# A change to a kernel

A Trainium2 kernel in Tile. Each change is traced through the code before it is run; then its result is given, and at the end why.

## The inputs

From the reference program:

~~~python
D_MODEL = 1024
BATCH = 1
SEQ = 256
DEPTH = 2
CHUNK = 64
Q_BLOCK = 128
EPS = 1e-6
GLA_HEADS = 4
GLA_DK = 64
GLA_DV = 128
GLA_RANK = 16
GLA_TAU = 16.0
DSA_HEADS = 4
DSA_HD = 128
IDX_HEADS = 8
IDX_HD = 64
TOPK_MAX = 256
DIFF_HEADS = 4
DIFF_HD = 64
BR_W = 512
N_BRANCH = 3
SIZES = [
    GLA_HEADS * GLA_DK, GLA_HEADS * GLA_DK, GLA_HEADS * GLA_DV, GLA_RANK, BR_W,
    DSA_HEADS * DSA_HD, DSA_HEADS * DSA_HD, DSA_HEADS * DSA_HD,
    IDX_HEADS * IDX_HD, IDX_HD, IDX_HEADS, BR_W,
    DIFF_HEADS * 2 * DIFF_HD, DIFF_HEADS * 2 * DIFF_HD, DIFF_HEADS * 2 * DIFF_HD, BR_W,
    N_BRANCH * D_MODEL,
]
N_IN = int(sum(SIZES))
SPLIT_AT = [int(s) for s in np.cumsum(SIZES)[:-1]]
kernel_name = "hybrid_gla_dsa_diff_chunk_causal"
F32 = jnp.float32
_drawn_inputs = setup_inputs
def setup_inputs(seed: int = 0) -> dict:
    key = jax.random.key(seed)
    ks = jax.random.split(key, 16)
    nrm = jax.random.normal
    L = DEPTH
    return {
        "x": nrm(ks[0], (BATCH, SEQ, D_MODEL), F32),
        "norm_g": 1.0 + 0.02 * nrm(ks[1], (L, D_MODEL), F32),
        "w_in": nrm(ks[2], (L, D_MODEL, N_IN), F32) * D_MODEL ** -0.5,
        "gla_wa2": nrm(ks[3], (L, GLA_RANK, GLA_HEADS * GLA_DK), F32) * GLA_RANK ** -0.5,
        "gla_ba": 1.0 + 0.1 * nrm(ks[4], (L, GLA_HEADS * GLA_DK), F32),
        "gla_norm_g": 1.0 + 0.02 * nrm(ks[5], (L, GLA_DV), F32),
        "dsa_qn_g": 1.0 + 0.02 * nrm(ks[6], (L, DSA_HD), F32),
        "dsa_kn_g": 1.0 + 0.02 * nrm(ks[7], (L, DSA_HD), F32),
        "diff_qn_g": 1.0 + 0.02 * nrm(ks[8], (L, DIFF_HD), F32),
        "diff_kn_g": 1.0 + 0.02 * nrm(ks[9], (L, DIFF_HD), F32),
        "diff_lq1": 0.1 * nrm(ks[10], (L, DIFF_HD), F32),
        "diff_lk1": 0.1 * nrm(ks[11], (L, DIFF_HD), F32),
        "diff_lq2": 0.1 * nrm(ks[12], (L, DIFF_HD), F32),
        "diff_lk2": 0.1 * nrm(ks[13], (L, DIFF_HD), F32),
        "w_br": nrm(ks[14], (L, N_BRANCH, BR_W, D_MODEL), F32) * BR_W ** -0.5,
        "w_out": nrm(ks[15], (L, D_MODEL, D_MODEL), F32) * D_MODEL ** -0.5,
    }
def setup_inputs(seed=0):
    import zlib
    import numpy as np
    out = dict(_drawn_inputs(seed))
    spreads = {}
    factors = {'gla_norm_g': 5.429,
     'dsa_qn_g': 8.0,
     'dsa_kn_g': 8.0,
     'diff_qn_g': 6.161,
     'diff_kn_g': 6.248,
     'diff_lq1': 3.288,
     'diff_lk1': 4.727,
     'diff_lq2': 8.0,
     'diff_lk2': 8.0}
    for name, (base, spread) in spreads.items():
        noise = np.random.default_rng([zlib.crc32(name.encode()), seed]).standard_normal(out[name].shape)
        drawn = base * np.exp(spread * noise) if base else spread * noise
        out[name] = __import__('jax').numpy.asarray(drawn.astype(out[name].dtype))
    for name, factor in factors.items():
        out[name] = (out[name] * factor).astype(out[name].dtype)
    return out
~~~

## The kernel

This version passes the check below.

~~~python
import math
from contextlib import ExitStack
import concourse.bass as bass
import concourse.tile as tile
from concourse import mybir
from concourse._compat import with_exitstack
F32 = mybir.dt.float32
F32R = mybir.dt.float32r
BF16 = mybir.dt.bfloat16
AF = mybir.ActivationFunctionType
OP = mybir.AluOpType
AX = mybir.AxisListType.X
PSUM = bass.MemoryType.PSUM
L, T, D, BR = 2, 256, 1024, 512
NB = 3
P = 128
NOSYNC = mybir.DependencyInfo(mybir.DependencyClass.NoSync, mybir.DependencyReason.DATA)
CH = 512
KD8 = D // P
EPS = 1e-6
SMALL = 104
TOPK = 64
HALVES = ((slice(0, 64), slice(64, 128)), (slice(64, 128), slice(0, 64)))
NEG = -1e30
MASKED = -3.0e38
TAKEN = -3.4028234e38
COL = dict(gq=0, gk=256, gv=512, ga=1024, gz=1040, bq=1552, bk=2064, bv=2576, iq=3088, ik=3600,
           iw=3664, bz=3672, cq=4184, ck=4696, cv=5208, cz=5720, gate=6232)
ORDER = ["bq", "cq", "ck", "gate2", "cz", "bk", "cv", "gq", "iq", "bv", "gv", "gz", "bz", "gate0", "gate3",
         "gate4", "br0", "gate5", "gate1", "br1", "out00", "out10", "out01", "out11"]
BRANCHES = (0, 2, 1)
UNIT, NUNIT = {}, 0
for _c in ORDER:
    UNIT[_c] = NUNIT
    NUNIT += 2 * NB if _c.startswith("br") else 2 if _c.startswith("out") else 4
def columns(*widths):
    at, res = 0, {}
    for name, w in widths:
        res[name] = (at, at + w)
        at += w
    return res, at
PK, NPK = columns(("ind", 2), ("qg", L), ("kg", L), ("dqg", L), ("dkg", L), ("glag", L * P))
PT, NPT = columns(("m0", P), ("m1", P), ("lam", L * 4 * 64))
HOLD = 3
MERGE_WAIT = 4
WARM = 10
AHEAD1 = 2
FIRST = 1
Y = dict(sm0=0, qk0=1, qk=3, dsa0=6, dec0=8, diff0=1, gla0=0, att0=3, top=1, blog=2, bpT=11, by=6, clog=4,
         cpT=2, cy=2, za=17, q2=5, st=27, go=9)
BUFS = dict(w2=6, kp=25, w4=6, ev=2, raw=5, wt=6, ahead=21)
@with_exitstack
def trunk(ctx: ExitStack, tc: tile.TileContext, x_in, units, wsmall, eye, pack, ptmp, wa2b, out):
    nc = tc.nc
    V, A, G, TE = nc.vector, nc.scalar, nc.gpsimd, nc.tensor
    cp = ctx.enter_context(tc.tile_pool(name="cp", bufs=1))
    wp = ctx.enter_context(tc.tile_pool(name="wp", bufs=1))
    sp = ctx.enter_context(tc.tile_pool(name="sp", bufs=1))
    pp = ctx.enter_context(tc.tile_pool(name="pp", bufs=4, space=PSUM))
    cnt = [0]
    def nm(s):
        cnt[0] += 1
        return f"{s}_{cnt[0]}"
    def w2(shape, dt=F32, n="w2"):
        return sp.tile(shape, dt, tag="w2", bufs=BUFS["w2"], name=nm(n))
    def ev(shape, dt=F32, n="ev"):
        return sp.tile(shape, dt, tag="ev", bufs=BUFS["ev"], name=nm(n))
    def kp(shape, dt=F32, n="kp"):
        return sp.tile(shape, dt, tag="kp", bufs=BUFS["kp"], name=nm(n))
    def w4(shape, dt=F32, n="w4"):
        return sp.tile(shape, dt, tag="w4", bufs=BUFS["w4"], name=nm(n))
    def tiny(w, n="t"):
        return sp.tile([P, w], F32, tag="tiny", bufs=24, name=nm(n))
    def pj(shape, n="pj"):
        return pp.tile(shape, F32, tag="pj", bufs=4, name=nm(n))
    def at(shape, n="at"):
        return pp.tile(shape, F32, tag="at", bufs=4, name=nm(n))
    x = cp.tile([P, 2, D], F32, name="x")
    HV = [slice(h * 512, h * 512 + 512) for h in range(2)]
    def xload(t):
        for h in HV:
            nc.sync.dma_start(x[:, t, h], x_in[t * P:(t + 1) * P, h])
    eyeg = cp.tile([P, P + L * KD8], F32, name="eyeg")
    ident, gT = eyeg[:, :P], eyeg[:, P:]
    half = cp.tile([P, 16], F32, name="half")
    warm = cp.tile([P, 16], F32, name="warm")
    pk = cp.tile([P, NPK], F32, name="pk")
    wah = cp.tile([P, L, 256], F32R, name="wah")
    wal = cp.tile([P, L, 256], F32R, name="wal")
    def pkc(name, a=0, b=None):
        s, e = PK[name]
        return pk[:, s + a:(e if b is None else s + b)]
    def ptc(pt, name, a=0, b=None):
        s, e = PT[name]
        return pt[:, s + a:(e if b is None else s + b)]
    class Stream:
        def __init__(self):
            self.made, self.splits, self.after = [], [], {}
        def hold(self, j, evac):
            if j < len(self.splits):
                for a, b in zip(self.splits[j], evac):
                    tc.add_manual_dep(a.ins, b.ins.name, NOSYNC, reason="order")
            else:
                self.after[j] = evac
        def need(self, i, ahead=None):
            ahead = BUFS["ahead"] if ahead is None else ahead
            while len(self.made) < min(L * NUNIT, i + 1 + ahead):
                j = len(self.made)
                raw = wp.tile([P, 1024], F32, tag="raw", bufs=BUFS["raw"], name=nm("raw"))
                nc.sync.dma_start(raw, units[j])
                hi = wp.tile([P, 1024], F32R, tag="whi", bufs=BUFS["wt"], name=nm("whi"))
                lo = wp.tile([P, 1024], F32R, tag="wlo", bufs=BUFS["wt"], name=nm("wlo"))
                self.splits.append((A.activation(hi, raw, AF.Copy), V.tensor_sub(lo, raw, hi.bitcast(F32))))
                if j in self.after:
                    self.hold(j, self.after[j])
                self.made.append((hi.rearrange("p (k n) -> p k n", k=2), lo.rearrange("p (k n) -> p k n", k=2)))
            return self.made[i]
    ws = Stream()
    class Flow:
        def __init__(self):
            self.tasks, self.done = [], set()
        def start(self, gen, wait, need=()):
            self.tasks.append([wait, set(need), gen])
        def pump(self):
            for task in list(self.tasks):
                if not task[1] <= self.done:
                    continue
                if task[0] > 0:
                    task[0] -= 1
                    continue
                try:
                    task[0] = next(task[2]) - 1
                except StopIteration:
                    self.tasks.remove(task)
        def until(self, marks):
            while not marks <= self.done:
                self.pump()
    flow = Flow()
    def mm3(ps, lh, ll, rh, rl, first, last):
        TE.matmul(ps, lh, rh, start=first, stop=False)
        TE.matmul(ps, lh, rl, start=False, stop=False)
        TE.matmul(ps, ll, rh, start=False, stop=last)
    def rstd(ss, n, dim):
        v, r = tiny(n, "v"), tiny(n, "r")
        G.tensor_scalar(v, ss, 1.0 / dim, EPS, op0=OP.mult, op1=OP.add)
        G.tensor_tensor(r, v, half[:, :n], op=OP.pow)
        return r
    def split(ps, shape, n, mk=None):
        mk = mk or w2
        hi, lo = mk(shape, F32R, n + "h"), mk(shape, F32R, n + "l")
        A.activation(hi, ps, AF.Copy)
        V.tensor_sub(lo, ps, hi.bitcast(F32))
        return hi, lo
    hTh = cp.tile([P, KD8, T], F32R, name="hTh")
    hTl = cp.tile([P, KD8, T], F32R, name="hTl")
    ss = [cp.tile([P, 2], F32, name=f"ss{t}") for t in range(2)]
    def sumsq(t, hf):
        junk = w2([P, 512], BF16, "junk")
        A.activation(junk, x[:, t, HV[hf]], AF.Square, scale=1.0 / math.sqrt(D), accum_out=ss[t][:, hf:hf + 1])
    def norm_in(l, t):
        v, r = tiny(1, "v"), tiny(1, "r")
        V.scalar_tensor_tensor(v, ss[t][:, 0:1], EPS, ss[t][:, 1:2], op0=OP.add, op1=OP.add)
        G.tensor_tensor(r, v, half[:, :1], op=OP.pow)
        tt = slice(t * P, t * P + P)
        for hf in range(2):
            h = w2([P, 512], F32, "h")
            V.tensor_scalar_mul(h, x[:, t, HV[hf]], r)
            ps = at([P, 4, P], "hps")
            for j in range(4):
                TE.transpose(ps[:, j], h[:, j * P:(j + 1) * P], ident)
            for j in range(4):
                k = 4 * hf + j
                g = gT[:, l * KD8 + k:l * KD8 + k + 1]
                e = (A.activation(hTh[:, k, tt], ps[:, j], AF.Copy, scale=g),
                     V.scalar_tensor_tensor(hTl[:, k, tt], ps[:, j], g, hTh[:, k, tt].bitcast(F32),
                                            op0=OP.mult, op1=OP.subtract))
        if t == 0:
            ws.hold(l * NUNIT + HOLD, e)
    def project(jobs):
        for ps, lhs, u, r, nk, ts in jobs:
            for i in r:
                wh, wl = ws.need(u + i)
                for kk in range(2):
                    k = 2 * i + kk
                    for t in ts:
                        mm3(ps[t], *lhs(k, t), wh[:, kk], wl[:, kk], k == 0, k == nk - 1)
                    flow.pump()
    def hT(k, t):
        return hTh[:, k, t * P:(t + 1) * P], hTl[:, k, t * P:(t + 1) * P]
    def accs(c):
        return [pj([P, CH], c) for _ in range(2)]
    def proj(c, base, nu=4, lhs=hT, u=None):
        ps = accs(c)
        project([(ps, lhs, base + UNIT[c] if u is None else u, range(nu), 2 * nu, (0, 1))])
        return ps
    def proj_first(base):
        p0, p1 = accs(ORDER[0]), accs(ORDER[1])
        u0, u1 = base + UNIT[ORDER[0]], base + UNIT[ORDER[1]]
        project([(p0, hT, u0, range(4), KD8, (0,)), (p1, hT, u1, range(AHEAD1), KD8, (0,)),
                 (p0, hT, u0, range(4), KD8, (1,))])
        yield p0
        project([(p1, hT, u1, range(AHEAD1), KD8, (1,)), (p1, hT, u1, range(AHEAD1, 4), KD8, (0, 1))])
        yield p1
    def headnorm(ps, nh, dh):
        sq = ev([P, CH], F32, "sq")
        A.activation(sq, ps, AF.Square)
        ss = tiny(nh, "ss")
        V.tensor_reduce(ss, sq.rearrange("p (h d) -> p h d", h=nh), axis=AX, op=OP.add)
        r = rstd(ss, nh, dh)
        n = ev([P, CH], F32, "qn")
        V.tensor_tensor(n.rearrange("p (h d) -> p h d", h=nh), ps.rearrange("p (h d) -> p h d", h=nh),
                        r.unsqueeze(2).to_broadcast([P, nh, dh]), op=OP.mult)
        return n
    def transposed(n):
        ps = at([P, 4, P], "qkT")
        for b in range(4):
            TE.transpose(ps[:, b], n[:, b * P:(b + 1) * P], ident)
        return ps
    def qkT(n, gain, hi, lo):
        ps = transposed(n)
        A.activation(hi, ps, AF.Copy, scale=gain)
        V.scalar_tensor_tensor(lo, ps, gain, hi.bitcast(F32), op0=OP.mult, op1=OP.subtract)
    def silu2(ps, n):
        th = ev([P, CH], F32, "th")
        A.activation(th, ps, AF.Tanh, scale=0.5)
        o = kp([P, CH], F32, n)
        V.scalar_tensor_tensor(o, th, 1.0, ps, op0=OP.add, op1=OP.mult)
        return o
    def yT(y):
        ps = at([P, 4, P], "yT")
        for b in range(4):
            TE.transpose(ps[:, b], y[:, b * P:(b + 1) * P], ident)
        return [[a[:, k] for k in range(4)] for a in split(ps, [P, 4, P], "yT", kp)]
    m01 = cp.tile([P, 2, P], F32R, name="m01")
    negi = cp.tile([P, P], BF16, name="negi")
    rowsb = cp.tile([P, P], BF16, name="rowsb")
    colsb = cp.tile([P, T], BF16, name="colsb")
    gains = cp.tile([P, 2 * L], F32, name="gains")
    nlam = cp.tile([P, L], F32, name="nlam")
    def constants():
        nc.sync.dma_start(pk, pack)
        pt = w4([P, NPT], F32, "pt")
        nc.sync.dma_start(pt, ptmp)
        wa = w2([P, L, 256], F32, "wa")
        nc.sync.dma_start(wa, wa2b)
        A.activation(wah, wa, AF.Copy)
        V.tensor_sub(wal, wa, wah.bitcast(F32))
        A.activation(m01[:, 0], ptc(pt, "m0"), AF.Copy)
        A.activation(m01[:, 1], ptc(pt, "m1"), AF.Copy)
        A.activation(negi, ident, AF.Copy, scale=NEG)
        G.memset(rowsb[:, :64], 1.0)
        G.memset(rowsb[:, 64:], 0.0)
        G.memset(colsb[:, :T - 64], 0.0)
        G.memset(colsb[:, T - 64:], NEG)
        V.tensor_scalar_mul(gains[:, :L], pkc("qg"), 1.0 / math.sqrt(128.0))
        V.tensor_scalar_mul(gains[:, L:], pkc("dqg"), 0.125)
        for l in range(L):
            li = 0.8 - 0.6 * math.exp(-0.3 * l)
            e = tiny(2, "lame")
            for i in range(2):
                pr = sp.tile([P, 64], F32, tag="lamp", bufs=2, name=nm("lamp"))
                s = tiny(1, "lams")
                V.tensor_mul(pr, ptc(pt, "lam", (l * 4 + 2 * i) * 64, (l * 4 + 2 * i + 1) * 64),
                             ptc(pt, "lam", (l * 4 + 2 * i + 1) * 64, (l * 4 + 2 * i + 2) * 64))
                V.tensor_reduce(s, pr, axis=AX, op=OP.add)
                A.activation(e[:, i:i + 1], s, AF.Exp)
            d = tiny(1, "lamd")
            V.tensor_sub(d, e[:, 1:2], e[:, 0:1])
            V.tensor_scalar_add(nlam[:, l:l + 1], d, -li)
    idle = w2([P, CH], BF16, "idle")
    V.memset(idle, 0.0)
    ps = pj([P, CH], "idle")
    for _ in range(WARM):
        TE.matmul(ps, idle[:, :P], idle, start=True, stop=True)
    G.memset(half, -0.5)
    A.activation(warm, half, AF.Tanh)
    xload(0)
    nc.sync.dma_start(eyeg, eye)
    for t in range(2):
        for h in range(2):
            sumsq(t, h)
        norm_in(0, t)
        if t == 0:
            ws.need(FIRST, 0)
            xload(1)
    for l in range(L):
        base = l * NUNIT
        li = 0.8 - 0.6 * math.exp(-0.3 * l)
        yTs = {}
        wsh = wp.tile([P, KD8 * SMALL], F32R, tag="wsh", bufs=1, name=nm("wsh"))
        wsl = wp.tile([P, KD8 * SMALL], F32R, tag="wsl", bufs=1, name=nm("wsl"))
        wsh3 = wsh.rearrange("p (k n) -> p k n", k=KD8)
        wsl3 = wsl.rearrange("p (k n) -> p k n", k=KD8)
        bqT = [(kp([P, 4, P], F32R, "bqh"), kp([P, 4, P], F32R, "bql")) for _ in range(2)]
        bkT = (w4([P, 4, T], F32R, "bkh"), w4([P, 4, T], F32R, "bkl"))
        tts = [slice(t * P, t * P + P) for t in range(2)]
        def cq_task(mark, ps, dst):
            n = headnorm(ps, 8, 64)
            yield Y["qk"]
            ps, gain = transposed(n), gains[:, L + l:L + l + 1]
            for c, (own, other) in enumerate(HALVES):
                A.activation(dst[c][own], ps[own], AF.Copy, scale=gain[own])
            for c, (own, other) in enumerate(HALVES):
                V.scalar_tensor_tensor(dst[c][other], ps[own], gain[own], dst[c][own].bitcast(F32),
                                       op0=OP.mult, op1=OP.subtract)
            flow.done.add(mark)
        def ck_task(mark, ps, tt):
            n = headnorm(ps, 8, 64)
            yield Y["qk"]
            ps, gain = transposed(n), pkc("dkg", l, l + 1)
            for c, (own, other) in enumerate(HALVES):
                A.activation(ckT[c][own, :, tt], ps[own], AF.Copy, scale=gain[own])
                V.scalar_tensor_tensor(ckT[2 + c][own, :, tt], ps[own], gain[own], ckT[c][own, :, tt].bitcast(F32),
                                       op0=OP.mult, op1=OP.subtract)
                A.activation(ckT[c][other, :, tt], ps[own], AF.Copy, scale=gain[own])
            flow.done.add(mark)
        def qk_task(mark, ps, nh, dh, gain, hi, lo):
            n = headnorm(ps, nh, dh)
            yield Y["qk"]
            qkT(n, gain, hi, lo)
            flow.done.add(mark)
        smT = (sp.tile([P, T], F32R, tag="smh", bufs=1, name=nm("smh")),
               sp.tile([P, T], F32R, tag="sml", bufs=1, name=nm("sml")))
        ikT = (sp.tile([P, T], F32R, tag="ikh", bufs=1, name=nm("ikh")),
               sp.tile([P, T], F32R, tag="ikl", bufs=1, name=nm("ikl")))
        iws = sp.tile([P, 2, 8], F32, tag="iws", bufs=2, name=nm("iws"))
        def load_small():
            wsr = w4([P, KD8 * SMALL], F32, "wsr")
            nc.sync.dma_start(wsr, wsmall[l])
            A.activation(wsh, wsr, AF.Copy)
            V.tensor_sub(wsl, wsr, wsh.bitcast(F32))
        def small_task():
            G.memset(smT[0][96:P].bitcast(F32), 1.0)
            G.memset(smT[1][96:P].bitcast(F32), 0.0)
            ps = at([SMALL, T], "small")
            for k in range(KD8):
                mm3(ps, wsh3[:, k], wsl3[:, k], hTh[:, k], hTl[:, k], k == 0, k == KD8 - 1)
            sm = w2([P, T], F32, "sm")
            A.activation(sm[:SMALL], ps, AF.Copy)
            A.activation(ikT[0][0:64], ps[0:64], AF.Copy)
            A.activation(ikT[0][64:P], ps[0:64], AF.Copy)
            V.tensor_sub(ikT[1][0:64], ps[0:64], ikT[0][0:64].bitcast(F32))
            A.activation(ikT[1][64:P], ikT[1][0:64].bitcast(F32), AF.Copy)
            A.activation(smT[0][:SMALL], ps, AF.Copy)
            V.tensor_sub(smT[1][:SMALL], ps, smT[0][:SMALL].bitcast(F32))
            yield 3
            tp = at([P, 2, SMALL], "iw")
            for t in range(2):
                TE.transpose(tp[:, t], sm[:SMALL, tts[t]], ident[:SMALL, :SMALL])
            V.tensor_scalar_mul(iws, tp[:, :, 96:104], 0.125 / math.sqrt(8.0))
            flow.done.add("iw")
        def project_T(c):
            for bp in range(2):
                ps = pj([P, 2, T], c)
                for j in range(2):
                    cb = slice((2 * bp + j) * P, (2 * bp + j + 1) * P)
                    for k in range(KD8):
                        wh, wl = ws.need(base + UNIT[c] + k // 2)
                        mm3(ps[:, j], wh[:, k % 2, cb], wl[:, k % 2, cb], hTh[:, k], hTl[:, k], k == 0, k == KD8 - 1)
                        if k % 4 == 3:
                            flow.pump()
                yield ps
        def split_iq(ps):
            even, odd = w2([P, 2, T], F32R, "iqe"), w2([P, 2, T], F32R, "iqo")
            A.activation(even[0:64], ps[0:64], AF.Copy)
            A.activation(odd[64:P], ps[64:P], AF.Copy)
            V.tensor_sub(even[64:P], ps[0:64], even[0:64].bitcast(F32))
            V.tensor_sub(odd[0:64], ps[64:P], odd[64:P].bitcast(F32))
            return even, odd
        def dsa_index(t):
            S = (t + 1) * P
            acc = sp.tile([P, T], F32, tag="acc", bufs=2, name=nm("acc"))
            first = True
            per = CH // S
            for half_ in range(2):
                for b0 in range(0, 4, per):
                    ps = at([P, per, S], "dots")
                    for j in range(per):
                        b = b0 + j
                        q = iqT[b // 2][half_]
                        TE.matmul(ps[:, j], q[:, b % 2, tts[t]], ikT[0][:, :S], start=True, stop=False)
                        TE.matmul(ps[:, j], q[:, b % 2, tts[t]], ikT[1][:, :S], start=False, stop=True)
                    rl = w2([P, per, S], F32, "relu")
                    A.activation(rl, ps, AF.Relu)
                    for j in range(per):
                        h = 2 * (b0 + j) + half_
                        w = iws[:, t, h:h + 1]
                        if first:
                            V.tensor_scalar(acc[:, :S], rl[:, j], w, 0.0, op0=OP.mult, op1=OP.add)
                        else:
                            V.scalar_tensor_tensor(acc[:, :S], rl[:, j], w, acc[:, :S], op0=OP.mult, op1=OP.add)
                        first = False
                    yield 1
            G.memset(acc[0:64, S - 64:S], MASKED)
            work = sp.tile([P, T], F32, tag="work", bufs=2, name=nm("work"))
            src = acc
            for r in range(TOPK // 8):
                m8 = tiny(8, "m8")
                V.max(m8, src[:, :S])
                V.match_replace(work[:, :S], m8, src[:, :S], TAKEN)
                src = work
                yield Y["top"]
            ns = sp.tile([P, T], BF16, tag="ns", bufs=2, name=nm("ns"))
            nf = sp.tile([P, T], BF16, tag="nf", bufs=1, name=nm("nf"))
            V.tensor_tensor(ns[:, :S], work[:, :S], acc[:, :S], op=OP.is_equal)
            V.tensor_scalar(nf[:, :S], acc[:, :S], 0.0, 0.0, op0=OP.mult, op1=OP.not_equal)
            V.tensor_max(ns[:, :S], ns[:, :S], nf[:, :S])
            G.memset(ns[0:64, S - 64:S], 1.0)
            notsel[t] = ns
        def softmax_rows(ps, j, S, p, negm, sums, i):
            A.activation(p, ps[:, j], AF.Exp, bias=negm[:, i:i + 1], accum_out=sums[:, i:i + 1])
        def av(pT, vs, t):
            o = at([P, 4, P], "av")
            for h in range(4):
                hs = slice(h * P, h * P + P)
                for s in range(t + 1):
                    mm3(o[:, h], *pT[h][s], vs[s][0][:, hs], vs[s][1][:, hs], s == 0, s == t)
            return o
        def transposed_probs(pt, h0, per, t, pT):
            ps = at([P, per, t + 1, P], "pT")
            for j in range(per):
                for s in range(t + 1):
                    TE.transpose(ps[:, j, s], pt[:, j, s * P:(s + 1) * P], ident)
            hi, lo = split(ps, [P, per, t + 1, P], "pT")
            for j in range(per):
                pT[h0 + j] = [(hi[:, j, s], lo[:, j, s]) for s in range(t + 1)]
        def dsa_attend(t):
            S = (t + 1) * P
            per = CH // S
            sums, negm = tiny(4, "sums"), tiny(4, "negm")
            pT, prob = {}, {}
            for h0 in range(0, 4, per):
                ps = at([P, per, S], "blog")
                TE.matmul(ps, negi, notsel[t][:, :S].unsqueeze(1).to_broadcast([P, per, S]), start=True, stop=False)
                for j in range(per):
                    mm3(ps[:, j], bqT[t][0][:, h0 + j], bqT[t][1][:, h0 + j], bkT[0][:, h0 + j, :S],
                        bkT[1][:, h0 + j, :S], False, j == per - 1)
                V.tensor_reduce(negm[:, h0:h0 + per], ps, axis=AX, op=OP.max, negate=True)
                prob[h0] = w2([P, per, S], F32, "bp")
                for j in range(per):
                    softmax_rows(ps, j, S, prob[h0][:, j], negm, sums, h0 + j)
                yield 1
            rs = tiny(4, "rs")
            V.reciprocal(rs, sums)
            for h in range(4):
                p = prob[h // per * per][:, h % per]
                V.tensor_scalar_mul(p, p, rs[:, h:h + 1])
            yield Y["blog"]
            for h0 in range(0, 4, per):
                ps = at([P, per, t + 1, P], "pT")
                for j in range(per):
                    for s in range(t + 1):
                        TE.transpose(ps[:, j, s], prob[h0][:, j, s * P:(s + 1) * P], ident)
                hh = slice(h0, h0 + per)
                for s in range(t + 1):
                    hi, lo = (a[:, hh, tts[t]] if s == 0 else a[:, hh] for a in bpT[s])
                    A.activation(hi, ps[:, :, s], AF.Copy)
                    V.tensor_sub(lo, ps[:, :, s], hi.bitcast(F32))
                yield 1
            flow.done.add(f"bp{t}")
        def dsa_out():
            his, los = [], []
            for hp in range(2):
                o = at([P, 2, T], "av")
                for j in range(2):
                    h = 2 * hp + j
                    hs = slice(h * P, h * P + P)
                    v = [(a[:, hs] for a in val["bv"][s]) for s in range(2)]
                    mm3(o[:, j], *v[0], *(a[:, h] for a in bpT[0]), True, False)
                    mm3(o[:, j, P:], *v[1], *(a[:, h] for a in bpT[1]), False, True)
                y = w2([P, CH], F32, "yb")
                V.scalar_tensor_tensor(y, o.rearrange("p j t -> p (j t)"), 0.5, val["bz"][hp], op0=OP.mult, op1=OP.mult)
                hi, lo = split(y, [P, CH], "yb", kp)
                his.append(hi.rearrange("p (j t) -> p j t", j=2))
                los.append(lo.rearrange("p (j t) -> p j t", j=2))
                yield 1
            for t in range(2):
                yTs[1, t] = [[a[h // 2][:, h % 2, tts[t]] for h in range(4)] for a in (his, los)]
                flow.done.add(f"y1{t}")
        def dsa_task():
            flow.start(dsa_out(), Y["by"], {"bp0", "bp1", "bv", "bz"})
            yield from dsa_index(0)
            flow.start(dsa_attend(0), Y["att0"], {"bq0", "bk0"})
            yield from dsa_index(1)
            flow.start(dsa_attend(1), Y["att0"], {"bq1", "bk0", "bk1"})
        def diff_task(t):
            S = (t + 1) * P
            per = CH // S
            sums, negm = tiny(8, "sums"), tiny(8, "negm")
            ratio, c1 = tiny(4, "ratio"), tiny(4, "c1")
            pT, prob = {}, {}
            for h0 in range(0, 4, per):
                for c in range(2):
                    i0 = c * 4 + h0
                    ps = at([P, per, S], "clog")
                    TE.matmul(ps, rowsb, colsb[:, T - S:].unsqueeze(1).to_broadcast([P, per, S]),
                              start=True, stop=False)
                    for j in range(per):
                        h = h0 + j
                        q = cqT[t][c]
                        TE.matmul(ps[:, j], q[:, h], ckT[c][:, h, :S], start=False, stop=False)
                        TE.matmul(ps[:, j], q[:, h], ckT[2 + c][:, h, :S], start=False, stop=j == per - 1)
                    V.tensor_reduce(negm[:, i0:i0 + per], ps, axis=AX, op=OP.max, negate=True)
                    p = w2([P, per, S], F32, "cp")
                    for j in range(per):
                        softmax_rows(ps, j, S, p[:, j], negm, sums, i0 + j)
                    prob[h0, c] = p
                    yield 1
                hh = slice(h0, h0 + per)
                r2 = tiny(4, "r2")
                V.reciprocal(r2[:, :per], sums[:, 4 + h0:4 + h0 + per])
                V.scalar_tensor_tensor(ratio[:, hh], r2[:, :per], nlam[:, l:l + 1], sums[:, hh],
                                       op0=OP.mult, op1=OP.mult)
                V.reciprocal(c1[:, hh], sums[:, hh])
                for j in range(per):
                    V.scalar_tensor_tensor(prob[h0, 0][:, j], prob[h0, 1][:, j], ratio[:, h0 + j:h0 + j + 1],
                                           prob[h0, 0][:, j], op0=OP.mult, op1=OP.add)
            yield Y["clog"]
            for h0 in range(0, 4, per):
                transposed_probs(prob[h0, 0], h0, per, t, pT)
                yield 1
            yield Y["cpT"]
            o = av(pT, val["cv"], t)
            ss = tiny(4, "ss")
            junk = w2([P, CH], F32, "junk")
            for h in range(4):
                A.activation(junk[:, h * P:(h + 1) * P], o[:, h], AF.Square, scale=c1[:, h:h + 1],
                             accum_out=ss[:, h:h + 1])
            r = rstd(ss, 4, 128)
            f = tiny(4, "f")
            V.scalar_tensor_tensor(f, r, 0.5 * (1.0 - li), c1, op0=OP.mult, op1=OP.mult)
            y = w2([P, CH], F32, "yc")
            for h in range(4):
                hs = slice(h * P, h * P + P)
                V.scalar_tensor_tensor(y[:, hs], o[:, h], f[:, h:h + 1], val["cz"][t][:, hs], op0=OP.mult, op1=OP.mult)
            yield Y["cy"]
            yTs[2, t] = yT(y)
            flow.done.add(f"y2{t}")
        Es, kd, q2T = [], [], []
        decay = tiny(4, "decay")
        def decay_task():
            za = at([P, 2, 256], "za")
            for t in range(2):
                mm3(za[:, t], smT[0][:, tts[t]], smT[1][:, tts[t]], wah[:, l], wal[:, l], True, True)
            ab = w2([P, 2, 256], F32, "ab")
            A.activation(ab, za, AF.Abs)
            A.activation(ab, ab, AF.Exp, scale=-1.0)
            A.activation(ab, ab, AF.Ln, bias=1.0)
            la = w2([P, 2, 256], F32, "la")
            V.scalar_tensor_tensor(la, za, 0.0, ab, op0=OP.min, op1=OP.subtract)
            lah, lal = split(la, [P, 2, 256], "la")
            yield Y["za"]
            dec = at([P, 4], "dec")
            for h in range(4):
                for c in range(2):
                    TE.matmul(dec[c * 64:c * 64 + 64, h:h + 1], la[:, 1, h * 64:h * 64 + 64],
                              pkc("ind", c, c + 1), start=True, stop=True)
            A.activation(decay, dec, AF.Exp, scale=1.0 / 16.0)
            for t in range(2):
                Dp = at([P, 2, 256], "D")
                for c in range(2):
                    TE.matmul(Dp[:, c], m01[:, c], lah[:, t], start=True, stop=False)
                    TE.matmul(Dp[:, c], m01[:, c], lal[:, t], start=False, stop=True)
                E = kp([P, 2, 256], F32, "E")
                G.memset(E[64:P, 0], 0.0)
                A.activation(E[0:64, 0], Dp[0:64, 0], AF.Exp, scale=1.0 / 16.0)
                A.activation(E[:, 1], Dp[:, 1], AF.Exp, scale=1.0 / 16.0)
                Es.append(E)
                yield 1
            flow.done.add("dec")
        def gqk_task(ps_):
            q2s = []
            for t, ps in enumerate(ps_):
                q2 = w2([P, 4, 2, 64], F32, "q2")
                G.memset(q2[0:64, :, 1], 0.0)
                G.memset(q2[64:P, :, 0], 0.0)
                A.activation(q2[0:64, :, 0], ps[0:64, 0:256].rearrange("p (h d) -> p h d", h=4), AF.Copy)
                A.activation(q2[64:P, :, 1], ps[64:P, 0:256].rearrange("p (h d) -> p h d", h=4), AF.Copy)
                kf = w2([P, 4, 2, 64], F32, "kf")
                for c in range(2):
                    V.tensor_mul(kf[:, :, c], ps[:, 256:512].rearrange("p (h d) -> p h d", h=4),
                                 Es[t][:, c].rearrange("p (h d) -> p h d", h=4))
                kd.append(split(kf, [P, 4, 2, 64], "kd", kp))
                q2s.append(q2)
            yield Y["q2"]
            for t in range(2):
                qps = at([P, 4, P], "q2T")
                for h in range(4):
                    TE.transpose(qps[:, h], q2s[t][:, h].rearrange("p c d -> p (c d)"), ident)
                q2T.append(split(qps, [P, 4, P], "q2T", kp))
                yield 1
            flow.done.add("gq")
        def gla_task():
            carry = None
            S, o = [], []
            for t in range(2):
                sps = at([P, 4, P], "state")
                for h in range(4):
                    lh = kd[t][0][:, h].rearrange("p c d -> p (c d)")
                    ll = kd[t][1][:, h].rearrange("p c d -> p (c d)")
                    hs = slice(h * P, h * P + P)
                    mm3(sps[:, h], lh, ll, val["gv"][t][0][:, hs], val["gv"][t][1][:, hs], True, True)
                if t == 0:
                    carry = w2([P, 4, P], F32, "carry")
                    A.activation(carry[0:64], sps[64:P], AF.Copy)
                    A.activation(carry[64:P], sps[64:P], AF.Copy)
                    S.append(split(sps, [P, 4, P], "S"))
                else:
                    sd = w2([P, 4, P], F32, "sd")
                    V.tensor_tensor(sd, carry, decay.unsqueeze(2).to_broadcast([P, 4, P]), op=OP.mult)
                    V.tensor_tensor(sd, sps, sd, op=OP.add)
                    S.append(split(sd, [P, 4, P], "S"))
                yield 1
            ys = []
            for t in range(2):
                yield 1
                o = at([P, 4, P], "go")
                for h in range(4):
                    mm3(o[:, h], q2T[t][0][:, h], q2T[t][1][:, h], S[t][0][:, h], S[t][1][:, h], True, True)
                ss = tiny(4, "ss")
                junk = w2([P, CH], F32, "junk")
                for h in range(4):
                    A.activation(junk[:, h * P:(h + 1) * P], o[:, h], AF.Square, scale=0.125, accum_out=ss[:, h:h + 1])
                r = rstd(ss, 4, 128)
                f = tiny(4, "f")
                V.tensor_scalar_mul(f, r, 0.125 * 0.5)
                y = w2([P, CH], F32, "ya")
                for h in range(4):
                    hs = slice(h * P, h * P + P)
                    V.scalar_tensor_tensor(y[:, hs], o[:, h], f[:, h:h + 1], val["gz"][t][:, hs], op0=OP.mult, op1=OP.mult)
                ys.append(y)
            for t in range(2):
                yield Y["go"]
                yTs[0, t] = yT(ys[t])
                flow.done.add(f"y0{t}")
        notsel, val, th, mT = {}, {}, {}, {}
        bpT = [[w4([P, 4, T], F32R, "bpT") for _ in range(2)], [w2([P, 4, P], F32R, "bpT") for _ in range(2)]]
        flow.done.clear()
        cqT = [[kp([P, 4, P], F32R, "cq") for _ in range(2)] for _ in range(2)]
        ckT = [w4([P, 4, T], F32R, "ck") for _ in range(4)]
        for c, (own, other) in enumerate(HALVES):
            G.memset(ckT[2 + c][other].bitcast(F32), 0.0)
        heads = {
            "bq": (4, 128, gains[:, l:l + 1], bqT),
            "bk": (4, 128, pkc("kg", l, l + 1), [[a[:, :, tt] for a in bkT] for tt in tts]),
        }
        def merge_task(n, m):
            for t in range(2):
                ps = at([P, 4, P], "mT")
                for k in range(4):
                    TE.transpose(ps[:, k], m[t][:, k * P:(k + 1) * P], ident)
                hi, lo = kp([P, 4, P], F32R, "mTh"), kp([P, 4, P], F32R, "mTl")
                A.activation(hi, ps, AF.Copy, scale=0.5)
                V.scalar_tensor_tensor(lo, ps, 0.5, hi.bitcast(F32), op0=OP.mult, op1=OP.subtract)
                mT[n, t] = (hi, lo)
                yield 1
        def branches(n):
            m = [kp([P, CH], F32, "m") for _ in range(2)]
            for i, b in enumerate(BRANCHES):
                flow.until({f"y{b}{t}" for t in range(2)})
                pb = proj(f"br{n}", base, 2, lambda k, t: (yTs[b, t][0][k], yTs[b, t][1][k]),
                          base + UNIT[f"br{n}"] + 2 * i)
                for t in range(2):
                    g = th.pop((2 * b + n, t))
                    if i == 0:
                        V.scalar_tensor_tensor(m[t], g, 1.0, pb[t], op0=OP.add, op1=OP.mult)
                    else:
                        V.scalar_tensor_tensor(g, g, 1.0, pb[t], op0=OP.add, op1=OP.mult)
                        V.tensor_add(m[t], m[t], g)
            flow.start(merge_task(n, m), MERGE_WAIT)
        flow.start(dsa_task(), Y["dsa0"], {"iq", "iw"})
        flow.start(decay_task(), Y["dec0"], {"iw"})
        for t in range(2):
            flow.start(diff_task(t), Y["diff0"], {"cq0", "cq1", "ck0", "ck1", "cv", "cz"})
        flow.start(gla_task(), Y["gla0"], {"gq", "gv", "gz"})
        firsts = proj_first(base)
        for c in ORDER:
            if c.startswith("out"):
                break
            if c.startswith("br"):
                branches(int(c[2]))
                continue
            if c == "bz":
                val[c] = [silu2(ps.rearrange("p j t -> p (j t)"), c) for ps in project_T(c)]
                flow.done.add(c)
                continue
            if c == "iq":
                iqT = [split_iq(ps) for ps in project_T(c)]
                flow.done.add(c)
                continue
            ps_ = next(firsts) if c in ORDER[:2] else proj(c, base)
            if c == "bq":
                load_small()
                if l == 0:
                    constants()
                flow.start(small_task(), Y["sm0"])
            if c in heads:
                nh, dh, gain, dst = heads[c]
                for t in range(2):
                    flow.start(qk_task(f"{c}{t}", ps_[t], nh, dh, gain, *dst[t]), Y["qk0"])
            elif c == "cq":
                for t in range(2):
                    flow.start(cq_task(f"{c}{t}", ps_[t], cqT[t]), Y["qk0"])
            elif c == "ck":
                for t in range(2):
                    flow.start(ck_task(f"{c}{t}", ps_[t], tts[t]), Y["qk0"])
            elif c == "gq":
                flow.start(gqk_task(ps_), 0, {"dec"})
            elif c.startswith("gate"):
                for t in range(2):
                    th[int(c[4]), t] = kp([P, CH], F32, "gate")
                    A.activation(th[int(c[4]), t], ps_[t], AF.Tanh, scale=0.5)
            elif c[1] == "v":
                val[c] = [split(ps, [P, CH], c, kp) for ps in ps_]
                flow.done.add(c)
            else:
                val[c] = [silu2(ps, c) for ps in ps_]
                if c == "gz":
                    for g in val[c]:
                        g3 = g.rearrange("p (h d) -> p h d", h=4)
                        G.tensor_tensor(g3, g3, pkc("glag", l * P, l * P + P).unsqueeze(1).to_broadcast([P, 4, P]),
                                        op=OP.mult)
                flow.done.add(c)
        po = {(n, t): pj([P, CH], "out") for n in range(2) for t in range(2)}
        po_end = at([P, 256], "out") if l + 1 == L else None
        for h, n, t in ((0, 0, 0), (0, 0, 1), (0, 1, 0), (0, 1, 1), (1, 0, 0), (1, 1, 0), (1, 0, 1), (1, 1, 1)):
            cols = [(po[n, t], slice(0, CH))]
            if (l, n, t) == (L - 1, 1, 1):
                cols = [(po[n, t][:, :256], slice(0, 256)), (po_end, slice(256, CH))]
            for ps, c in cols:
                for k in range(4):
                    wh, wl = ws.need(base + UNIT[f"out{n}{h}"] + k // 2)
                    hi, lo = mT[h, t]
                    mm3(ps, hi[:, k], lo[:, k], wh[:, k % 2, c], wl[:, k % 2, c],
                        h == 0 and k == 0, h == 1 and k == 3)
                    if k % 2:
                        flow.pump()
                if h == 0:
                    continue
                xc = x[:, t, n * CH + c.start:n * CH + c.stop]
                V.tensor_add(xc, ps, xc)
                if l + 1 == L:
                    nc.sync.dma_start(out[t * P:(t + 1) * P, n * CH + c.start:n * CH + c.stop], xc)
                else:
                    sumsq(t, n)
                    if n == 1:
                        norm_in(l + 1, t)
def _lay_out(inputs):
    import numpy as np
    g = {k: np.asarray(v) for k, v in inputs.items()}
    w_in, w_br, w_out = g["w_in"], g["w_br"], g["w_out"]
    f = w_in.dtype
    def unit(w):
        n, m = w.shape
        return w.reshape(2, P, m).transpose(1, 0, 2).reshape(P, 2 * m)
    units = np.empty((L * NUNIT, P, 1024), f)
    small = np.empty((L, P, KD8 * SMALL), f)
    i = 0
    for l in range(L):
        for name in ORDER:
            n = int(name[-1]) if name[-1].isdigit() else 0
            if name.startswith("br"):
                parts = [w_br[l, b, h * 256:h * 256 + 256, n * CH:n * CH + CH] for b in BRANCHES for h in range(2)]
            elif name.startswith("out"):
                n, h0 = int(name[3]), 512 * int(name[4])
                parts = [w_out[l, h0 + h * 256:h0 + h * 256 + 256, n * CH:n * CH + CH] for h in range(2)]
            else:
                c = COL["gate"] + CH * n if name.startswith("gate") else COL[name]
                parts = [w_in[l, h * 256:h * 256 + 256, c:c + CH] for h in range(4)]
            for p in parts:
                units[i] = unit(p)
                i += 1
        s = np.concatenate([w_in[l, :, COL["ik"]:COL["ik"] + 64], w_in[l, :, COL["ga"]:COL["ga"] + 16],
                            np.zeros((D, 16), f), w_in[l, :, COL["iw"]:COL["iw"] + 8]], axis=1)
        small[l] = s.reshape(KD8, P, SMALL).transpose(1, 0, 2).reshape(P, KD8 * SMALL)
    pack, ptmp = np.zeros((P, NPK), f), np.zeros((P, NPT), f)
    def put(name, a):
        dst, (s, e) = (pack, PK[name]) if name in PK else (ptmp, PT[name])
        dst[:, s:e] = a
    r = np.arange(P)
    put("m0", ((r[None, :] < r[:, None]) & (r[:, None] < 64)).astype(f))
    put("m1", (r[None, :] < r[:, None]).astype(f))
    put("ind", np.stack([(r < 64), r >= 0], axis=1).astype(f))
    put("qg", g["dsa_qn_g"].T)
    put("kg", g["dsa_kn_g"].T)
    put("dqg", np.concatenate([g["diff_qn_g"].T] * 2, axis=0))
    put("dkg", np.concatenate([g["diff_kn_g"].T] * 2, axis=0))
    put("glag", np.broadcast_to(g["gla_norm_g"].reshape(1, L * P), (P, L * P)))
    lam = np.stack([g["diff_lq1"], g["diff_lk1"], g["diff_lq2"], g["diff_lk2"]], axis=1)
    put("lam", np.broadcast_to(lam.reshape(1, L * 4 * 64), (P, L * 4 * 64)))
    eye = np.concatenate([np.eye(P, dtype=f), g["norm_g"].reshape(L * KD8, P).T], axis=1)
    wa2b = np.zeros((P, L, 256), f)
    wa2b[64:80] = g["gla_wa2"].transpose(1, 0, 2)
    wa2b[SMALL] = g["gla_ba"]
    return {"x": g["x"].reshape(T, D), "units": units, "wsmall": small, "eye": eye, "pack": pack, "ptmp": ptmp,
            "wa2b": np.ascontiguousarray(wa2b)}
def kernel(**inputs):
    import numpy as np
    import concourse.bacc as bacc
    from concourse.bass_utils import run_bass_kernel_spmd as run
    nc = bacc.Bacc("TRN2", target_bir_lowering=False, num_devices=1)
    arrays, args = {}, []
    for name, a in _lay_out(inputs).items():
        a = np.ascontiguousarray(a)
        arrays[f"in_{name}"] = a
        args.append(nc.dram_tensor(f"in_{name}", a.shape, mybir.dt.from_np(a.dtype), kind="ExternalInput").ap())
    out = nc.dram_tensor("out", (T, D), F32, kind="ExternalOutput").ap()
    with tile.TileContext(nc, schedule_with_timeline_sim=True) as tc:
        trunk(tc, *args, out)
    r = run(nc, [arrays], core_ids=[0])
    return r.results[0]["out"].reshape(1, T, D)
~~~

## The check

Each version is built for the chip and then run in the instruction-level simulator with its race detector on. The run must end, and the outputs must be finite and agree with the reference within bounds. A version can fail by a data race, a semaphore race, a deadlock, NaN or inf, wrong values, a read of memory that it has not written, or a refusal by the build. The simulator fills memory that was never written with NaN and refuses most reads of bytes that still belong to an earlier tile. Tile gives a tile its slot at its first write; tiles of one tag take their slots in the order in which the code first writes them, while other ready work may be reordered; a deadlock over slots is found when the kernel is built.

## Change 1, to the kernel above

~~~diff
--- before.py
+++ after.py
@@ -48,7 +48,7 @@
 FIRST = 1
 Y = dict(sm0=0, qk0=1, qk=3, dsa0=6, dec0=8, diff0=1, gla0=0, att0=3, top=1, blog=2, bpT=11, by=6, clog=4,
          cpT=2, cy=2, za=17, q2=5, st=27, go=9)
-BUFS = dict(w2=6, kp=25, w4=6, ev=2, raw=5, wt=6, ahead=21)
+BUFS = dict(w2=8, kp=18, pair=6, w4=6, ev=2, raw=5, wt=6, ahead=21)
 @with_exitstack
 def trunk(ctx: ExitStack, tc: tile.TileContext, x_in, units, wsmall, eye, pack, ptmp, wa2b, out):
     nc = tc.nc
@@ -75,6 +75,10 @@
         return pp.tile(shape, F32, tag="pj", bufs=4, name=nm(n))
     def at(shape, n="at"):
         return pp.tile(shape, F32, tag="at", bufs=4, name=nm(n))
+    half = cp.tile([P, 16], F32, name="half")
+    warm = cp.tile([P, 16], F32, name="warm")
+    hTh = cp.tile([P, KD8, T], F32R, name="hTh")
+    hTl = cp.tile([P, KD8, T], F32R, name="hTl")
     x = cp.tile([P, 2, D], F32, name="x")
     HV = [slice(h * 512, h * 512 + 512) for h in range(2)]
     def xload(t):
@@ -82,8 +86,6 @@
             nc.sync.dma_start(x[:, t, h], x_in[t * P:(t + 1) * P, h])
     eyeg = cp.tile([P, P + L * KD8], F32, name="eyeg")
     ident, gT = eyeg[:, :P], eyeg[:, P:]
-    half = cp.tile([P, 16], F32, name="half")
-    warm = cp.tile([P, 16], F32, name="warm")
     pk = cp.tile([P, NPK], F32, name="pk")
     wah = cp.tile([P, L, 256], F32R, name="wah")
     wal = cp.tile([P, L, 256], F32R, name="wal")
@@ -140,6 +142,21 @@
         TE.matmul(ps, lh, rh, start=first, stop=False)
         TE.matmul(ps, lh, rl, start=False, stop=False)
         TE.matmul(ps, ll, rh, start=False, stop=last)
+    def mm2(ps, lh, ll, r, first, last):
+        TE.matmul(ps, lh, r, start=first, stop=last)
+        TE.matmul(ps[:, 0], ll, r[:, 0], start=False, stop=last)
+    def both(ps, o):
+        for i, p in enumerate(ps):
+            A.activation(o[:, 2 * i:2 * i + 2], p[:, :, 1], AF.Copy)
+            V.tensor_tensor(o[:, 2 * i:2 * i + 2], p[:, :, 0], o[:, 2 * i:2 * i + 2], op=OP.add)
+        return o
+    def pair(shape, n):
+        return sp.tile([P, 2] + shape, F32R, tag="pair", bufs=BUFS["pair"], name=nm(n))
+    def split2(ps, shape, n):
+        t = pair(shape, n)
+        A.activation(t[:, 0], ps, AF.Copy)
+        V.tensor_sub(t[:, 1], ps, t[:, 0].bitcast(F32))
+        return t
     def rstd(ss, n, dim):
         v, r = tiny(n, "v"), tiny(n, "r")
         G.tensor_scalar(v, ss, 1.0 / dim, EPS, op0=OP.mult, op1=OP.add)
@@ -151,8 +168,6 @@
         A.activation(hi, ps, AF.Copy)
         V.tensor_sub(lo, ps, hi.bitcast(F32))
         return hi, lo
-    hTh = cp.tile([P, KD8, T], F32R, name="hTh")
-    hTl = cp.tile([P, KD8, T], F32R, name="hTl")
     ss = [cp.tile([P, 2], F32, name=f"ss{t}") for t in range(2)]
     def sumsq(t, hf):
         junk = w2([P, 512], BF16, "junk")
@@ -410,12 +425,11 @@
         def softmax_rows(ps, j, S, p, negm, sums, i):
             A.activation(p, ps[:, j], AF.Exp, bias=negm[:, i:i + 1], accum_out=sums[:, i:i + 1])
         def av(pT, vs, t):
-            o = at([P, 4, P], "av")
+            ps = [at([P, 2, 2, P], "av") for _ in range(2)]
             for h in range(4):
-                hs = slice(h * P, h * P + P)
                 for s in range(t + 1):
-                    mm3(o[:, h], *pT[h][s], vs[s][0][:, hs], vs[s][1][:, hs], s == 0, s == t)
-            return o
+                    mm2(ps[h // 2][:, h % 2], *pT[h][s], vs[s][:, :, h * P:h * P + P], s == 0, s == t)
+            return both(ps, w2([P, 4, P], F32, "o"))
         def transposed_probs(pt, h0, per, t, pT):
             ps = at([P, per, t + 1, P], "pT")
             for j in range(per):
@@ -594,29 +608,30 @@
             carry = None
             S, o = [], []
             for t in range(2):
-                sps = at([P, 4, P], "state")
+                ps = [at([P, 2, 2, P], "state") for _ in range(2)]
                 for h in range(4):
                     lh = kd[t][0][:, h].rearrange("p c d -> p (c d)")
                     ll = kd[t][1][:, h].rearrange("p c d -> p (c d)")
-                    hs = slice(h * P, h * P + P)
-                    mm3(sps[:, h], lh, ll, val["gv"][t][0][:, hs], val["gv"][t][1][:, hs], True, True)
+                    mm2(ps[h // 2][:, h % 2], lh, ll, val["gv"][t][:, :, h * P:h * P + P], True, True)
+                sps = both(ps, w2([P, 4, P], F32, "state"))
                 if t == 0:
                     carry = w2([P, 4, P], F32, "carry")
                     A.activation(carry[0:64], sps[64:P], AF.Copy)
                     A.activation(carry[64:P], sps[64:P], AF.Copy)
-                    S.append(split(sps, [P, 4, P], "S"))
+                    S.append(split2(sps, [4, P], "S"))
                 else:
                     sd = w2([P, 4, P], F32, "sd")
                     V.tensor_tensor(sd, carry, decay.unsqueeze(2).to_broadcast([P, 4, P]), op=OP.mult)
                     V.tensor_tensor(sd, sps, sd, op=OP.add)
-                    S.append(split(sd, [P, 4, P], "S"))
+                    S.append(split2(sd, [4, P], "S"))
                 yield 1
             ys = []
             for t in range(2):
                 yield 1
-                o = at([P, 4, P], "go")
+                ps = [at([P, 2, 2, P], "go") for _ in range(2)]
                 for h in range(4):
-                    mm3(o[:, h], q2T[t][0][:, h], q2T[t][1][:, h], S[t][0][:, h], S[t][1][:, h], True, True)
+                    mm2(ps[h // 2][:, h % 2], q2T[t][0][:, h], q2T[t][1][:, h], S[t][:, :, h], True, True)
+                o = both(ps, w2([P, 4, P], F32, "o"))
                 ss = tiny(4, "ss")
                 junk = w2([P, CH], F32, "junk")
                 for h in range(4):
@@ -711,7 +726,7 @@
                     th[int(c[4]), t] = kp([P, CH], F32, "gate")
                     A.activation(th[int(c[4]), t], ps_[t], AF.Tanh, scale=0.5)
             elif c[1] == "v":
-                val[c] = [split(ps, [P, CH], c, kp) for ps in ps_]
+                val[c] = [split(ps, [P, CH], c, kp) if c == "bv" else split2(ps, [CH], c) for ps in ps_]
                 flow.done.add(c)
             else:
                 val[c] = [silu2(ps, c) for ps in ps_]
@@ -798,7 +813,7 @@
     import numpy as np
     import concourse.bacc as bacc
     from concourse.bass_utils import run_bass_kernel_spmd as run
-    nc = bacc.Bacc("TRN2", target_bir_lowering=False, num_devices=1)
+    nc = bacc.Bacc("TRN2", target_bir_lowering=False, num_devices=1, dynamic_dma_scratch_size=256)
     arrays, args = {}, []
     for name, a in _lay_out(inputs).items():
         a = np.ascontiguousarray(a)
~~~

### Trace

1. The diff, hunk by hunk.
 - `BUFS`: `w2` goes 6 to 8, `kp` goes 25 to 18, and a new `pair` has 6.
 - `half`, `warm`, `hTh` and `hTl` are created earlier in `cp`, with unchanged shapes.
 - New helpers are `mm2`, `both`, `pair` and `split2`. A `pair` tile is `[P, 2] + shape` F32R, 4 KiB per partition.
 - `av` uses two `at` tiles `[P, 2, 2, P]` and returns a `w2` tile.
 - `gla_task` makes the same change for `state` and `go`; `S` moves from `w2` to `pair`.
 - `cv` and `gv` move from `kp` to `pair`; `bv` stays in `kp`.
 - `Bacc` gets `dynamic_dma_scratch_size=256`.

2. Does it fit SBUF? Bytes per partition:
 - `cp`: x 8192, eyeg 576, half and warm 128, pk 1064 (padded 1088), wah and wal 4096, hTh and hTl 16384, m01 1024, negi, rowsb and colsb 1024, and ss, gains and nlam 128 padded. That is 32640.
 - `wp`: raw 20480, whi 24576, wlo 24576, wsh and wsl 6656. That is 76288.
 - `sp`: w2 16384, ev 4096, kp 36864, w4 24576, pair 24576, tiny 768, iws 128, smT and ikT 4096, acc and work 4096, ns 1024, nf 512, lamp 512. That is 117632.
 - The total is 226560. The Trainium skill's SBUF page gives 224 KiB active, 229376 bytes, from which the DMA-descriptor scratch is taken; with 256 reserved, about 229,000 remain. It fits by about 2,400. The same sum before the change is 212224 against about 212,800, which agrees with the passing code. All DMAs here are issued from `nc.sync`, so no software descriptor ring is in use.

3. Does `mm2` accumulate correctly? `TE.matmul(ps, lh, r, start=first, stop=last)` writes 256 columns: `ps[:, 0]` = lh·hi and `ps[:, 1]` = lh·lo. Then `TE.matmul(ps[:, 0], ll, r[:, 0], start=False, stop=last)` adds ll·hi. `[P, 2, 2, P]` fp32 is 2 KiB, one bank. Head 1's `start=True` clears the bank's bits only after head 0's matmuls have all been issued, and the PSUM page has matmul writes landing in issue order. For `t=1` in `av`, head 0 runs s=0 (start), s=1, then head 1 starts. On the chip accumulating after a `stop=True` is harmless, because the same page measures that flag as having no effect. The values are those of `mm3`.

4. Are `both` and `split2` legal? `both` copies `p[:, :, 1]` with ScalarE into `o`, then VectorE adds one PSUM input and one SBUF input: shapes `[P, 2, P]` throughout, one PSUM operand. `split2` writes `t[:, 0]` before `t[:, 1]` reads it. `val["gv"][t][:, :, h * P:h * P + P]` and `S[t][:, :, h]` are both `[P, 2, P]`. `carry[0:64]` from `sps[64:P]` is a ScalarE cross-partition copy, like the one on `ikT[1][64:P]`. Every byte is written before it is read.

5. Do `pair`, `at` and `w2` have enough slots? Each layer takes cv 2, gv 2, S 2 = 6 `pair` tiles. Layer 1's cv follows the end of layer 0's diff task, which `y2` marks, so that closes. `at` holds two tiles at once inside one task step, against 4. `w2` loses the four `S` tiles and gains `o` and `state`, which die before the next yield, and two slots were added.

6. Does `kp` have enough slots at 18? Eight tiles left the tag and seven slots were taken, but the peak may lie where cv and gv are already dead. The late part of layer 0 is run by hand.
 - y tiles: `yT` uses `split(..., kp)`, 2 tiles per t, so 4 for b=0 and 4 for b=2. `dsa_out` makes `split(y, [P, CH], "yb", kp)` for two hp, 4 more. Total 12. All are read by `br0` and again by `br1`.
 - Gates: gate2, gate0, gate3 and gate4 each hold 2. `th.pop((2 * b + n, t))` in `br0` consumes 0, 4 and 2. Gate3 stays, 2 tiles, until `br1` with b=1.
 - `m` for n=0: 2 tiles.
 After `br0`: 12 + 2 + 2 = 16. By then gq, gv, cz, gz, bz, kd and q2T are dead, since y0, y1 and y2 are done.

7. Next in `ORDER` is `gate5`. Its `proj` pumps 4 units × 2 = 8 times. `flow.start(merge_task(n, m), MERGE_WAIT)` waits 4 pumps; pump 5 writes mTh and mTl for t=0, and pump 6 those for t=1. `m` dies, and mT adds 4: 12 + 2 + 4 = 18. All 18 slots are held.
 Then `th[5, 0] = kp(...)` is first written by the Tanh: a 19th tile. With gate5 and gate1 the demand reaches 22, which 25 slots carried.

8. Can any of the 18 be freed without that write? mT is read only by the `out` matmuls, after `br1`. Gate3 is read in `br1`. The y0 tiles are read last by `br1`'s b=0 matmuls, which themselves need no new `kp` tile. Could the scheduler run those first? They write `pj` accumulators. `pj` has 4 slots, given in code order: gate5 takes 2, gate1 takes 2, then `br1`. Gate5's accumulators are freed only by its two Tanh instructions, which write `th[5, 0]` and `th[5, 1]`, and these wait for `kp`. So Tanh(gate5) waits on y0's release, which waits on the `br1` matmuls, which wait on `pj`, which waits on Tanh(gate5). The circle is closed, and reordering does not break it, because first writes within a tag keep code order.

9. Weighing: the arithmetic, shapes, PSUM bits and space hold. The `kp` shortage does not depend on timing: 18 tiles stay live across gate5 on any schedule. Slot deadlocks are found while building, before any value is computed, so the forecast is a deadlock over `kp` slots at gate5 of layer 0, or earlier if another point is also short.

Verdict before the run: it deadlocks (chance of passing: 4 in 100).

### Result

The version deadlocked.

~~~text
DeadlockException: Deadlock detected!
Tile gate_601_2602 (needed by I-2603, InstActivation from kernel.py::727) is waiting for a slot of tag 'kp' of pool 'sp' (bufs=18); all of that tag's slots are held by gate_223_848, gate_224_850, gate_558_2399, gate_559_2401, gate_585_2524, gate_586_2526, yTh_370_1504, yTh_388_1607, yTh_552_2368, yTh_579_2495, yTl_371_1505, yTl_389_1608, yTl_553_2369, yTl_580_2496, ybh_573_2474, ybh_583_2514, ybl_574_2475, ybl_584_2515.
Tile br0_613_2648 (needed by I-2656, InstMatmult from kernel.py::142) is waiting for a slot of tag 'pj' of pool 'pp' (bufs=4); all of that tag's slots are held by br0_605_2608, br0_606_2609, gate4_587_2528, gate4_588_2529.
Tile whi_497_2075 (needed by I-2077, InstActivation from kernel.py::115) is waiting for a slot of tag 'whi' of pool 'wp' (bufs=6); all of that tag's slots are held by whi_453_1883, whi_460_1919, whi_471_1973, whi_482_2015, whi_485_2027, whi_494_2063.
Tile raw_562_2405 (needed by I-2406, InstDMACopy from kernel.py::112) is waiting for a slot of tag 'raw' of pool 'wp' (bufs=5); all of that tag's slots are held by raw_496_2073, raw_534_2268, raw_543_2312, raw_547_2336, raw_555_2381.
If the tiles on a line above must be live at the same time, raise bufs= for their tag or give some of them another tag.
  line 823, in kernel: with tile.TileContext(nc, schedule_with_timeline_sim=True) as tc:
~~~

## Why change 1 failed

Another version passed the same check. Against the failing version:

~~~diff
--- before.py
+++ after.py
@@ -48,7 +48,7 @@
 FIRST = 1
 Y = dict(sm0=0, qk0=1, qk=3, dsa0=6, dec0=8, diff0=1, gla0=0, att0=3, top=1, blog=2, bpT=11, by=6, clog=4,
          cpT=2, cy=2, za=17, q2=5, st=27, go=9)
-BUFS = dict(w2=8, kp=18, pair=6, w4=6, ev=2, raw=5, wt=6, ahead=21)
+BUFS = dict(w2=6, kp=21, pair=6, w4=6, ev=2, raw=4, wt=5, ahead=21)
 @with_exitstack
 def trunk(ctx: ExitStack, tc: tile.TileContext, x_in, units, wsmall, eye, pack, ptmp, wa2b, out):
     nc = tc.nc
@@ -143,8 +143,11 @@
         TE.matmul(ps, lh, rl, start=False, stop=False)
         TE.matmul(ps, ll, rh, start=False, stop=last)
     def mm2(ps, lh, ll, r, first, last):
-        TE.matmul(ps, lh, r, start=first, stop=last)
-        TE.matmul(ps[:, 0], ll, r[:, 0], start=False, stop=last)
+        if not last or first:
+            TE.matmul(ps, lh, r, start=first, stop=False)
+        TE.matmul(ps[:, 0], ll, r[:, 0], start=False, stop=first and last)
+        if last and not first:
+            TE.matmul(ps, lh, r, start=False, stop=True)
     def both(ps, o):
         for i, p in enumerate(ps):
             A.activation(o[:, 2 * i:2 * i + 2], p[:, :, 1], AF.Copy)
~~~

The `kp` tag has 18 slots, and one more tile is needed before any can be released. In layer 0, by the printed numbers, all twelve y tiles are made before gate4's accumulators: eight `yTh`/`yTl` and four `ybh`/`ybl`. `br0` and `br1` both read them, so `br0` frees none. By the printed numbering, gate_223/224, gate_558/559 and gate_585/586 are gate2, gate0 and gate3, six more: 18. gate_601, numbered after gate4's accumulators and before br0_605, is then gate4's first Tanh output, the 19th.

Nothing frees a slot. Gate0's pair is read where `m[t]` is written, and `m` is a `kp` tile first written after gate4's. The accumulators gate4_587/588 wait for that Tanh and the one behind it, and br0_605/606 hold the other two `pj` slots, so br0_613 cannot start. The `whi` and `raw` lines are likely downstream.

The passing kernel had 25 slots. Moving `cv` and `gv` to `pair` takes nothing off this peak, since both are already dead there.

The repair's `kp=21` cures it: eight gates, twelve y tiles and `m[0]` make 21, then gate0's first tile frees a slot for `m[1]`. The rule, slots given in first-write order, is the stated check plus the message. The `mm2` hunk does not bear on this.

On a chip. The build stops while the instructions are being ordered, so no program exists and nothing reaches a chip.

The trace in hindsight. The forecast was right; the tag and the kind of circle were right, but the place was one gate late. Steps 6 and 8 decided it: the twelve y tiles live through `br1`, and the `kp` to `pj` circle.

Step 6 counted only "After br0: 12 + 2 + 2 = 16" and passed over the higher peak before it: 12 + 8 gates = 20, 21 with `m[0]`.

Step 7's "a 19th tile" for `th[5, 0]` is false: the 19th is gate4's, gate_601, with gate2, gate0 and gate3 held and no `m` or `mT`. Step 9 names gate5 of layer 0 too, and gate5 was never reached; its "or earlier if another point is also short" covers what happened. Its circle there stands in the code, not run.

The space sum, 226560, recounts correctly.

To carry over. When a tag loses slots because some users moved out, count its live tiles at every point in program order, including the moment before the first consumer frees any, and check that the moved tiles were alive at the peak.
